# A change to a kernel

A Trainium2 kernel in raw Bass. Each change is traced through the code before it is run; then its result is given, and at the end why.

## The inputs

From the reference program:

~~~python
D_MODEL = 2048
BATCH = 1
SEQ = 256
DEPTH = 1
N_META = 16
EPS = 1e-6
HG_HEADS = 8
HG_KDIM = 128
HG_VDIM = 128
HG_WIDTH_K = HG_HEADS * HG_KDIM
HG_WIDTH_V = HG_HEADS * HG_VDIM
HG_CHUNK = 64
AT_HEADS = 8
AT_HDIM = 128
AT_WIDTH = AT_HEADS * AT_HDIM
IDX_HEADS = 16
IDX_HDIM = 64
IDX_TOPK_MAX = 256
Q_BLOCK = 128
D_FF = 5632
CONV_W = 3
IN_SIZES = (HG_WIDTH_K, HG_WIDTH_K, HG_WIDTH_V, HG_WIDTH_V,
            AT_WIDTH, AT_WIDTH, AT_WIDTH,
            IDX_HEADS * IDX_HDIM, IDX_HDIM, IDX_HEADS,
            D_MODEL, D_MODEL)
D_IN = sum(IN_SIZES)
kernel_name = "hgrn2_dsa_gated_hybrid_block"
_drawn_inputs = setup_inputs
def setup_inputs(seed: int = 0) -> dict:
    key = jax.random.key(seed)
    ks = jax.random.split(key, 20)
    nrm = jax.random.normal
    f32 = jnp.float32
    def gain(k, shape):
        return 1.0 + 0.02 * nrm(k, shape, f32)
    return {
        "x": nrm(ks[0], (BATCH, SEQ, D_MODEL), f32),
        "meta_tokens": nrm(ks[1], (N_META, D_MODEL), f32),
        "attn_norm_w": gain(ks[2], (DEPTH, D_MODEL)),
        "w_in": nrm(ks[3], (DEPTH, D_MODEL, D_IN), f32) * D_MODEL ** -0.5,
        "hgrn_lb_logits": 0.5 * nrm(ks[4], (DEPTH + 1, HG_WIDTH_K), f32),
        "hgrn_norm_w": gain(ks[5], (DEPTH, HG_VDIM)),
        "idx_k_norm_w": gain(ks[6], (DEPTH, IDX_HDIM)),
        "w_branch_hgrn": nrm(ks[7], (DEPTH, HG_WIDTH_V, D_MODEL), f32) * HG_WIDTH_V ** -0.5,
        "w_branch_dsa": nrm(ks[8], (DEPTH, AT_WIDTH, D_MODEL), f32) * AT_WIDTH ** -0.5,
        "w_out": nrm(ks[9], (DEPTH, D_MODEL, D_MODEL), f32) * D_MODEL ** -0.5,
        "ffn_norm_w": gain(ks[10], (DEPTH, D_MODEL)),
        "w_ffn_gate": nrm(ks[11], (DEPTH, D_MODEL, D_FF), f32) * D_MODEL ** -0.5,
        "w_ffn_up": nrm(ks[12], (DEPTH, D_MODEL, D_FF), f32) * D_MODEL ** -0.5,
        "ffn_conv_w": nrm(ks[13], (DEPTH, CONV_W, D_FF), f32) * CONV_W ** -0.5,
        "ffn_conv_b": 0.01 * nrm(ks[14], (DEPTH, D_FF), f32),
        "w_ffn_down": nrm(ks[15], (DEPTH, D_FF, D_MODEL), f32) * D_FF ** -0.5,
        "final_norm_w": gain(ks[16], (D_MODEL,)),
    }
def setup_inputs(seed=0):
    import zlib
    import numpy as np
    out = dict(_drawn_inputs(seed))
    spreads = {}
    factors = {'attn_norm_w': 2.87,
     'hgrn_lb_logits': 2.773,
     'hgrn_norm_w': 6.902,
     'idx_k_norm_w': 3.861,
     'ffn_norm_w': 3.937,
     'ffn_conv_b': 28.5,
     'final_norm_w': 8.42}
    for name, (base, spread) in spreads.items():
        noise = np.random.default_rng([zlib.crc32(name.encode()), seed]).standard_normal(out[name].shape)
        drawn = base * np.exp(spread * noise) if base else spread * noise
        out[name] = __import__('jax').numpy.asarray(drawn.astype(out[name].dtype))
    for name, factor in factors.items():
        out[name] = (out[name] * factor).astype(out[name].dtype)
    return out
~~~

## The kernel

This version passes the check below. Parts that the changes do not touch are left out, as marked.

~~~python
from contextlib import ExitStack
import concourse.bass as bass
from concourse import mybir
F32 = mybir.dt.float32
F32R = mybir.dt.float32r
ACT = mybir.ActivationFunctionType
ALU = mybir.AluOpType
AX = mybir.AxisListType
ds = bass.ds
P = 128
D = 2048
KT = D // P
META, SEQ = 16, 256
T = META + SEQ
T0 = META - 2
TQ = T - T0
HEADS = 8
# ... lines 18 to 20 left out
CH = 16
NC = T // CH
# ... lines 23 to 32 left out
U_GATE = U_QFI + 24
U_ATT = U_GATE + 32
U_G = U_ATT + 24
U_MERGE = U_G + 8
# ... lines 37 to 42 left out
C_HQ, C_HG, C_AQ, C_IQ, C_IK, C_IW, C_GA, C_GB = 0, 3072, 4096, 7168, 8192, 8256, 8272, 10320
# ... lines 44 to 46 left out
V_C2, V_FIN, V_C = 0, 44, 60
UPDATE_BANKS = (3, 4, 6, 7)
ZB = HEADS * T * 4
class Steps:
    def __init__(self, sem):
        self.sem, self.base, self.per, self.i, self.j = sem, 0, 0, None, 0
# ... lines 53 to 59 left out
    def link(self, eng, ins):
        ins.then_inc(self.sem, 1)
        self.j += 1
        eng.wait_ge(self.sem, self.value())
def hybrid_block(nc, x, meta_tokens, attn_norm_w, w_in, hgrn_lb_logits, hgrn_norm_w, idx_k_norm_w,
# ... lines 65 to 67 left out
    with ctx:
# ... lines 69 to 71 left out
        def at(name, offset, shape, dt=F32):
            size = 4
            for n in shape[1:]:
                size *= n
            assert offset + size <= SLAB, (name, offset + size)
            return nc.alloc_sbuf_tensor_at(name, shape, dt, offset=ORIGIN + offset, align_bytes=8)
# ... lines 78 to 87 left out
        R = [133120 + ZB * j for j in range(9)]
        BIAS = R[8]
        STG = BIAS + 2304
        CON = STG + 4112
# ... lines 92 to 97 left out
        band = at("band", R[3], [P, HEADS, T])
        band_rows = at("band_rows", R[6], [CH, HEADS, T])
# ... lines 100 to 110 left out
        diff = [at(f"diff{a}", R[5] + 2176 * a, [P, 2 * NC, CH]) for a in range(2)]
        pairs = [at(f"pairs{a}", R[5] + 4352 + 2176 * a, [P, 2 * NC, CH]) for a in range(2)]
        z_att = at("z_att", R[4], [P, 24, T])
# ... lines 114 to 120 stand in the diff
        qkv_st = at("qkv_st", STG, [P, 3, T])
        probs = at("probs", R[7], [P, 2, T])
        v_keys = at("v_keys", R[7] + 2176, [P, 3, P])
# ... lines 124 to 127 left out
        ya_hi = at("ya_hi", R[4], [P, HEADS, TQ], F32R)
        ya_lo = at("ya_lo", R[5], [P, HEADS, TQ], F32R)
# ... lines 130 to 132 left out
        yh_hi = at("yh_hi", R[0], [P, HEADS, TQ], F32R)
        yh_lo = at("yh_lo", R[1], [P, HEADS, TQ], F32R)
        gates = [at(f"gates{a}", R[6] + 2064 * a, [P, 2, TQ]) for a in range(4)]
        h_res = at("h_res", R[0], [P, KT, TQ])
        x_st = [at(f"x_st{a}", R[3] + 3072 * a, [P, 3, 256]) for a in range(2)]
        h_sq = at("h_sq", R[7], [P, TQ])
        ssq = at("ssq", R[7] + 1032, [P, TQ])
# ... lines 140 to 144 left out
        f_sq = [at(f"f_sq{a}", R[0] + 16512 + 2048 * a, [P, 2, SEQ]) for a in range(8)]
        f_rs = at("f_rs", R[0] + 16512 + 16384, [P, SEQ])
# ... lines 147 to 150 left out
        ones = at("ones", CON + 512, [P, P])
# ... lines 152 to 154 left out
        vec_c = at("vec_c", CON + 1888, [P, V_C])
        eps = at("eps", CON + 2144, [P, 1])
        spare = at("spare", CON + 2152, [P, 6])
# ... lines 158 to 162 left out
        ps = [ctx.enter_context(nc.psum_tensor(f"ps{i}", [P, 512], F32)) for i in range(8)]
        gate_spill = nc.dram_tensor("gate_spill", (P, 2 * KT, TQ), F32).ap()
        def sem(name):
            return ctx.enter_context(nc.semaphore(name))
        landed = [sem("landed0"), sem("landed1")]
        hi_ready = sem("hi_ready")
        lo_ready = sem("lo_ready")
        projected = sem("projected")
        z_free = sem("z_free")
        gates_free = sem("gates_free")
        merge_free = sem("merge_free")
# ... lines 174 to 210 left out
        band_taken = sem("band_taken")
# ... lines 212 to 216 left out
        spilled = [sem("spilled0"), sem("spilled1")]
        band_zeroed = sem("band_zeroed")
        band_spread = sem("band_spread")
        pads_zeroed = sem("pads_zeroed")
        staged = sem("staged")
        turned = sem("turned")
        tok_copied = sem("tok_copied")
        step_done = sem("step_done")
        state_ready = sem("state_ready")
# ... lines 226 to 236 left out
        ya_ready = sem("ya_ready")
# ... lines 238 to 245 left out
        yh_ready = sem("yh_ready")
# ... lines 247 to 254 left out
        ssq_ready = sem("ssq_ready")
        ssq_sum = sem("ssq_sum")
# ... lines 257 to 260 left out
        conv_ready = sem("conv_ready")
        silu_ready = sem("silu_ready")
        hid_ready = sem("hid_ready")
# ... lines 264 to 270 stand in the diff
        f_turned = sem("f_turned")
        f_copied = sem("f_copied")
        stored = sem("stored")
# ... lines 274 to 276 left out
        w_cols = w_in[0].rearrange("(k p) n -> p k n", p=P)
# ... lines 278 to 288 left out
        def _(sp):
            sp.dma_start(x_tok[0][0:META, :], meta_tokens).then_inc(x_in[0], 16)
            for t in range(2):
                sp.dma_start(x_tok[1 + t][:], x_rows[:, t, :]).then_inc(x_in[1 + t], 16)
# ... lines 293 to 296 left out
            for tile, row, src, n in rows:
                sp.dma_start(vec_rows[row:row + n, tile, :],
                             src.rearrange("a (r c) -> (a r) c", c=P)).then_inc(vec_in, 16)
# ... lines 300 to 304 left out
            def load(p, slot, source, guarded=True):
                if guarded:
                    sp.wait_ge(lo_ready, 2 * p - 2)
                sp.dma_start(raw[slot][:], source).then_inc(landed[slot], 16)
            def columns(first, count, source, c0):
                with sp.Fori(0, count // 2) as i:
                    for b in range(2):
                        load(2 * i + (first + b), (first + b) % 2, source[:, :, ds(512 * i + (c0 + 256 * b), 256)])
            load(0, 0, w_cols[:, :, C_IQ:C_IQ + 256], False)
            load(1, 1, w_cols[:, :, C_IQ + 256:C_IQ + 512], False)
            columns(2, 2, w_cols, C_IQ + 512)
            p = U_KI // 2
            sp.wait_ge(lo_ready, 2 * p - 2)
            for c, src, n in ((0, C_IK, 64), (64, C_IK, 64), (128, C_IW, 16)):
# ... lines 319 to 325 stand in the diff
                    p = U_MERGE // 2 + b
                    sp.wait_ge(lo_ready, 4 * i + (2 * p - 2))
                    for branch, src in ((0, bh_cols), (1, bd_cols)):
                        sp.dma_start(raw_b[p % 2][:, branch, :, :], src[:, :, ds(512 * i + 256 * b, 256)])\
                          .then_inc(landed[p % 2], 16)
            columns(U_OUT // 2, 8, wo_cols, 0)
            for half, (u_ff, u_down) in enumerate(((U_FF, U_DOWN), (U_FF2, U_DOWN2))):
                with sp.Fori(0, FH // 2) as i:
# ... lines 334 to 336 left out
                def down(p, slot, row):
                    sp.wait_ge(lo_ready, 2 * p - 2)
                    sp.dma_start(raw_d[slot], wd_rows[:, row, :]).then_inc(landed[slot], 16)
                first = u_down // 2
# ... lines 341 to 344 left out
            for j in range(4):
                for t in range(2):
                    sp.wait_ge(f_copied, 2 * j + t + 1)
                    cols = slice(512 * j, 512 * j + 512)
                    sp.dma_start(out[0, P * t:P * t + P, cols], out_tok[:, t, cols]).then_inc(stored, 16)
            sp.wait_ge(stored, 8 * 16)
        @block.gpsimd
        def _(pool):
            steps = Steps(pool_step)
            for tile in (ident, bias2, onehot):
                pool.memset(tile[:], 0.0).then_inc(pool_step, 1)
            pool.memset(ones[:], 1.0).then_inc(consts, 1)
# ... lines 357 to 379 left out
            for t in range(2):
                pool.wait_ge(chosen, t + 1)
                pool.affine_select(out=bias[:, t, :], in_=bias[:, t, :], compare_op=ALU.is_ge, fill=-BIG,
# ... lines 383 to 390 stand in the diff
            pool.wait_ge(prep_done, 4)
            def stage(c, slot):
# ... lines 393 to 398 stand in the diff
                pool.tensor_copy(a_st[slot][:], band[:, :, tok]).then_inc(staged, 1)
            for c in range(2):
                stage(c, c)
            with pool.Fori(1, 8) as i:
# ... lines 403 to 405 left out
            pool.wait_ge(step_done, 2 * (NC - 1) - 2)
# ... lines 407 to 411 left out
            pool.wait_ge(step_done, 2 * NC)
# ... lines 413 to 417 left out
            def gate_pair(n, slot):
                pool.dma_start(gates[slot][:], gate_spill[:, :, :].rearrange("p (g k) t -> p g k t", g=2)
                               [:, :, n, :]).then_inc(gate_in[slot], 16)
# ... lines 421 to 429 left out
            def x_panel(slot, cols):
                pool.dma_start(x_st[slot][:, 1:3, :], x_rows[:, :, cols]).then_inc(x_st_in[slot], 16)
                pool.dma_start(x_st[slot][0:META, 0, :], meta_tokens[:, cols]).then_inc(x_st_in[slot], 16)
# ... lines 433 to 444 stand in the diff
                x_panel(b, slice(256 * b, 256 * b + 256))
            with pool.Fori(0, 3) as i:
                steps.enter(i, 8)
                for b in range(2):
                    pool.wait_ge(xt_turned, 4 * i + (2 * b + 2))
                    x_panel(b, ds(512 * i + (512 + 256 * b), 256))
                    for a in range(2):
# ... lines 452 to 465 stand in the diff
            def products(acc, s, ks, mov_hi, mov_lo, wk=None, first=0, last=KT - 1):
                for k in ks:
                    mm(acc, w_hi[s][:, k, :], mov_hi(k), start=(k == first), stop=False)
                    mm(acc, w_hi[s][:, k, :], mov_lo(k), start=False, stop=False)
                    ins = mm(acc, w_lo[s][:, k, :], mov_hi(k), start=False, stop=(k == last))
                return ins
            def tokens(t0, hi=u_hi, lo=u_lo, end=T):
                return lambda k: hi[:, k, t0:end], lambda k: lo[:, k, t0:end]
            def project(n, s, bank, t0, parts=((0, KT),), between=()):
                pe.wait_ge(lo_ready, n + 1)
                for q, (a, b) in enumerate(parts):
                    ins = products(ps[bank][:, 0:T - t0], s, range(a, b), *tokens(t0))
                    if q == len(parts) - 1:
                        ins.then_inc(projected, 1)
# ... lines 480 to 488 left out
            def first_units(n, ks):
                for k in ks:
                    pe.wait_ge(lo_ready, n + 1)
                    pe.wait_ge(ul_ready, k + 1)
                    ins = products(ps[n][:, 0:TQ], n, (k,), *tokens(T0))
                    if k == KT - 1:
                        ins.then_inc(projected, 1)
            beside = {9: (0, 0, 4), 10: (0, 4, 5), 11: (0, 5, 6), 12: (0, 6, 7), 13: (0, 7, 8), 14: (1, 0, 4),
                      15: (1, 4, 8)}
            for k in range(KT):
                if k >= 6:
                    pe.wait_ge(ul_ready, k - 5)
                bank, cols = ps[2 + k % 6], slice(P * k, P * k + P)
# ... lines 502 to 516 left out
            def key_squares():
                pe.wait_ge(key_sq, 1)
                mm(ps[2][:, 0:T], ones[:], k_sq[:], start=True, stop=True).then_inc(key_sum, 1)
# ... lines 520 to 544 left out
            with pe.Fori(0, 4) as i:
                for u in range(8):
# ... lines 547 to 549 left out
                    if u == 0:
                        pe.wait_ge(band_taken, i + 1)
                    for s in (2 * u, 2 * u + 1):
                        pe.wait_ge(pair_ready, 16 * i + (s + 1))
                        for a in range(2):
                            o = ps[2 + a][0:CH, 0:T].rearrange("p (c t) -> p c t", t=CH)[:, :, s:CH]
# ... lines 556 to 573 stand in the diff
                    ins = mm(o[:, CH * j:CH * j + CH], state[:, h0 + j, :], q_st[slot][:, h0 + j, :],
                             start=False, stop=True, skip_group_check=True)
                if update:
                    for j in range(4):
                        tok = slice(32 * j, 32 * j + CH)
                        ins = mm(ps[UPDATE_BANKS[j]][:, 0:P], kv_tok[tok, 0, :], kv_tok[tok, 1, :],
                                 start=True, stop=True)
                ins.then_inc(step_done, 1)
# ... lines 582 to 586 left out
            with pe.Fori(0, 2) as i:
                for u in range(12):
                    n = U_ATT + u
                    pe.wait_ge(z_free, 12 * i + (n - 32 + 1))
                    cuts, jobs = [0], []
                    for j, (t_turn, t_step) in enumerate(when[u % 3]):
                        kk, slot, h0, st = half_chunk(i, 4 * (u // 3) + u % 3 + j)
                        cuts += [t_turn, t_step]
                        jobs += [lambda a=(slot, h0, st): turn(*a), lambda a=(kk, slot, h0, st): step(*a)]
# ... lines 596 to 604 stand in the diff
                    pe.wait_ge(o_std, h - 5)
                mm(ps[2 + h % 6][:, 0:TQ], ones[:], o_sq[:, h, :], start=True, stop=True).then_inc(o_sum, 1)
            pe.wait_ge(o_std, HEADS)
            with pe.Fori(0, 2) as i:
                for u in range(4):
# ... lines 610 to 627 left out
                    def values(i=i, u=u):
                        pe.wait_ge(p_copied, 8 * i + 2 * (u + 1))
                        pe.wait_ge(ya_ready, 4 * i + (u + 1))
                        mm(ps[2][:, 0:TQ], v_keys[0:CH, 0, :], p_meta[:], start=True, stop=False)
                        mm(ps[2][:, 2:TQ], v_keys[:, 1, :], p_keys[:, 0, :], start=False, stop=False)
                        mm(ps[2][:, 2:TQ], v_keys[:, 2, :], p_keys[:, 1, :], start=False, stop=True)\
                            .then_inc(pv_done, 1)
# ... lines 635 to 656 stand in the diff
                for u in range(4):
                    n = U_OUT + u
                    if u % 2 == 0:
                        pe.wait_ge(x_st_in[u // 2], 32 * i + 32)
                    pe.wait_ge(out_free, 4 * i + (u + 1))
                    bank = 4 + u % 2
                    for t in range(2):
                        nc.tensor.transpose(ps[bank][:, META + P * t:META + P * t + P],
                                            x_st[u // 2][:, 1 + t, P * (u % 2):P * (u % 2) + P], ident[:])
                    nc.tensor.transpose(ps[bank][:, 0:META], x_st[u // 2][0:META, 0, P * (u % 2):P * (u % 2) + P],
                                        ident[0:META, 0:META]).then_inc(xt_turned, 1)
                    pe.wait_ge(lo_ready, 4 * i + (n + 1))
                    for k in range(KT):
                        if u == 0 and k >= 14:
                            pe.wait_ge(m_ready, k + 1)
# ... lines 672 to 678 stand in the diff
                    ins = products(ps[4 * half + u][:, 0:cols], (u_ff + u) % 4, ks, *tokens(t0, m_hi, m_lo, TQ))
                    if ks[-1] == KT - 1:
                        ins.then_inc(projected, 1)
                if half == 0:
                    pe.wait_ge(out_free, 18)
                    pe.wait_ge(lo_ready, u_ff + 3)
                    for k in range(KT):
# ... lines 686 to 688 left out
                    pe.wait_ge(lo_ready, u_ff + 4)
# ... lines 690 to 692 left out
                with pe.Fori(1 - half, FH // 2) as i:
                    for u in range(4):
                        pe.wait_ge(lo_ready, 4 * i + (u_ff + u + 1))
                        pe.wait_ge(ff_taken, 4 * i + (2 * FH * half + u + 1))
                        gate_up(u, range(KT))
                def down(n, s, u, tile, half=half):
                    pe.wait_ge(lo_ready, n + 1)
                    first = isinstance(tile, int) and tile == 0
# ... lines 701 to 712 left out
                    ins.then_inc(projected, 1)
# ... lines 714 to 718 left out
                down(u_down + 1, (u_down + 1) % 4, 1, 0)
                pe.wait_ge(hidl_ready, FH * (half + 1))
                with pe.Fori(0, 5) as i:
# ... lines 722 to 736 stand in the diff
                                                  h_res[:, k, 2 + P * t:2 + P * t + P], ident[:])
                    ins.then_inc(f_turned, 1)
        @block.scalar
        def _(act):
# ... lines 741 to 743 left out
            def round_unit(n, m, landed_at):
                if m > 3:
                    act.wait_ge(projected, n - 3)
# ... lines 747 to 779 left out
            activation(spare[:, 0:1], eps[:], ACT.Sqrt).then_inc(gates_free, 2)
            activation(spare[:, 1:2], eps[:], ACT.Copy).then_inc(relu_done, 4)
# ... lines 782 to 789 left out
            activation(x_tok[2][:], x_tok[2][:], ACT.Copy, scale=rstat[:, 2:3]).then_inc(x_normed, 1)
# ... lines 791 to 831 left out
            def gate_unit(i, u, split):
# ... lines 833 to 847 left out
                if u >= 2:
                    act.wait_ge(spilled[b], 64 * i + 16 * (u // 2))
                act.wait_ge(projected, 8 * i + (U_GATE + u + 1))
                activation(gate_st[b][:], ps[(U_GATE + u) % 2][:, 0:TQ], ACT.Copy).then_inc(gates_free, 1)
                act.wait_ge(gates_free, 8 * i + (u + 3))
                act.dma_start(gate_spill[:, ds(8 * i + u, 1), :].rearrange("p a t -> p (a t)"), gate_st[b][:])\
                    .then_inc(spilled[b], 16)
                if u == 7:
# ... lines 856 to 867 stand in the diff
            def att_unit(i, u, split):
                k = 4 * (u // 3) + u % 3
                if u % 3 == 2:
                    copy_tok(16 * i + k)
                    split()
                    copy_tok(16 * i + (k + 1))
                else:
# ... lines 875 to 886 stand in the diff
                act.wait_ge(o_sum, h + 1)
                activation(o_rs[:, h, :], ps[2 + h % 6][:, 0:TQ], ACT.Sqrt, bias=eps[:], scale=1.0 / P)\
                    .then_inc(o_std, 1)
            def head_unit(i, u, split):
                h1 = 4 * i + (u + 1)
                act.wait_ge(v_turned, h1)
                activation(v_keys[0:CH, 0, :], ps[6][0:CH, 0:P], ACT.Copy).then_inc(v_copied, 1)
                activation(v_keys[:, 1:3, :], ps[6][:, P:3 * P].rearrange("p (a b) -> p a b", a=2), ACT.Copy)\
# ... lines 895 to 903 left out
                activation(p_keys[:].rearrange("p a b -> p (a b)"), ps[6][:], ACT.Copy).then_inc(p_copied, 1)
                activation(p_meta[:], ps[7][0:CH, 0:TQ], ACT.Copy).then_inc(p_copied, 1)
# ... lines 906 to 910 left out
            act.wait_ge(z_free, U_MERGE - 32 + 2)
            for h in range(HEADS + 1):
                if h < HEADS:
                    activation(z_g[:, h, :], z_g[:, h, :], ACT.Silu).then_inc(g_ready, 1)
                if h:
                    act.wait_ge(o_gated, h)
                    activation(yh_hi[:, h - 1, :], z_v[:, h - 1, T0:T], ACT.Copy).then_inc(yh_hi_ready, 1)
# ... lines 918 to 927 left out
            def out_unit(i, u, split):
                act.wait_ge(xt_turned, 4 * i + (u + 1))
                settle()
                activation(h_res[:, ds(4 * i + u, 1), :].rearrange("p a t -> p (a t)"), ps[4 + u % 2][:, T0:T],
                           ACT.Copy).then_inc(xt_ready, 1)
                split()
            loop(U_OUT, 4, 4, out_unit, early=1)
            act.wait_ge(ssq_sum, 1)
            activation(h_rs[:], ps[6][:, 0:TQ], ACT.Sqrt, bias=eps[:], scale=1.0 / D).then_inc(h_std, 1)
            for k in range(KT):
                act.wait_ge(u2_ready, k + 1)
                activation(m_hi[:, k, :], u_tmp[k % 4][:], ACT.Copy).then_inc(u2h_ready, 1)
# ... lines 940 to 956 left out
            for b in range(8):
                act.wait_ge(down_added, 8 + b + 1)
                act_in = h_res[:].rearrange("p (g u) t -> p u g t", u=2)[:, b // 4, 2 * (b % 4):2 * (b % 4) + 2, 2:TQ]
                activation(f_sq[b][:], act_in, ACT.Square).then_inc(f_sq_ready, 1)
            act.wait_ge(f_sum, 1)
            activation(f_rs[:], ps[0][:, 0:SEQ], ACT.Sqrt, bias=eps[:], scale=1.0 / D).then_inc(f_std, 1)
            for j in range(4):
                for t in range(2):
                    act.wait_ge(f_turned, 2 * j + t + 1)
                    activation(out_tok[:, t, 512 * j:512 * j + 512], ps[2 * j + t][:], ACT.Copy).then_inc(f_copied, 1)
        @block.vector
        def _(dve):
            v = nc.vector
            steps = Steps(dve_step)
            link = lambda ins: steps.link(dve, ins)
            def rest(n, m):
                dve.wait_ge(hi_ready, n + 1)
                v.tensor_tensor(w_lo[m % 4][:], raw[(m // 2) % 2][:, :, P * (m % 2):P * (m % 2) + P],
                                w_hi[m % 4][:].bitcast(F32), ALU.subtract).then_inc(lo_ready, 1)
# ... lines 976 to 1028 left out
            v.tensor_scalar(iw_tok[:].rearrange("p a b -> p (a b)"), ps[6][:, 0:32],
                            (IDXH ** -0.5) * (64 ** -0.5), None, ALU.mult).then_inc(key_ready, 1)
            ahead(9, 9)
            dve.wait_ge(key_ready, 2)
            with dve.Fori(0, 4) as i:
                for u in range(4):
# ... lines 1035 to 1037 left out
                    for t in range(2):
                        ins = v.scalar_tensor_tensor(score[t][:], relu[u % 2][t][:],
# ... lines 1040 to 1042 left out
                    dve.wait_ge(projected, 4 * i + (m + 1))
# ... lines 1044 to 1049 left out
            for u in range(8):
# ... lines 1051 to 1053 left out
                if u < 4:
                    top_keys(u // 2, 4)
                    if u % 2:
                        t = u // 2
                        link(v.tensor_scalar(bias[:, t, :], score[t][:], TAKEN, BIG, ALU.is_equal, ALU.mult))
                        v.tensor_scalar(bias[:, t, :], bias[:, t, :], -BIG, None, ALU.add).then_inc(chosen, 1)
# ... lines 1060 to 1072 left out
                dve.wait_ge(projected, m + 1)
# ... lines 1074 to 1082 left out
            with dve.Fori(0, 4) as i:
                steps.enter(i, 17)
                for u in range(8):
# ... lines 1086 to 1088 left out
                    for s in (2 * u, 2 * u + 1):
# ... lines 1090 to 1095 left out
                        v.tensor_tensor(pairs[s % 2][:, :, s:CH], diff[s % 2][:, :, s:CH],
                                        zf(z_q, i)[:, :, s:CH], ALU.mult).then_inc(pair_ready, 1)
# ... lines 1098 to 1107 left out
                v.tensor_tensor(zf(z_q, i), zf(z_q, i), diff[0][:], ALU.mult)
                dve.wait_ge(prep_x, 2 * i + 2)
                v.tensor_tensor(zf(z_k, i), zf(z_k, i), diff[1][:], ALU.mult).then_inc(prep_done, 1)
                dve.wait_ge(prep_done, i + 1)
                dve.wait_ge(band_used, 16 * i + 16)
                for a in range(2):
                    ins = v.tensor_copy(band_rows[:, ds(2 * i + a, 1), :].rearrange("p a t -> p (a t)"),
                                        ps[2 + a][0:CH, 0:T])
# ... lines 1116 to 1125 stand in the diff
                s = state[:, h0:h0 + 4, :]
                link(v.tensor_tensor(s, s, decay[:, h0:h0 + 4, ds(c, 1)].to_broadcast([P, 4, P]), ALU.mult))
                for j in range(4):
                    ins = v.tensor_tensor(state[:, h0 + j, :], ps[UPDATE_BANKS[j]][:, 0:P], state[:, h0 + j, :], ALU.add)
                ins.then_inc(state_ready, 1)
            with dve.Fori(0, 2) as i:
                steps.enter(i, 16)
                for u in range(12):
                    m = U_ATT + u
                    k = 4 * (u // 3) + u % 3
                    ahead(12 * i + m, m)
                    advance(16 * i + k, 8 * i + k // 2, 4 * (k % 2))
                    dve.wait_ge(projected, 12 * i + (m + 1))
                    v.tensor_copy(z_att[:, ds(12 * i + u, 1), :].rearrange("p a t -> p (a t)"), ps[m % 2][:, 0:T])\
                        .then_inc(z_free, 1)
# ... lines 1141 to 1148 stand in the diff
            for h in range(4):
                dve.wait_ge(o_std, h + 1)
                v.reciprocal(o_rs[:, h, :], o_rs[:, h, :]).then_inc(o_rsqrt, 1)
# ... lines 1152 to 1154 left out
            with dve.Fori(0, 2) as i:
                steps.enter(i, 16)
                for u in range(4):
# ... lines 1158 to 1165 left out
                    v.tensor_scalar(stat[:, 0:3], stat[:, 0:3], -1.0, None, ALU.mult).then_inc(max_ready, 1)
# ... lines 1167 to 1172 left out
                    v.tensor_scalar(probs2[:], probs2[:], stat[0:2, 10:11], None, ALU.mult).then_inc(p_ready, 1)
# ... lines 1174 to 1179 left out
                    dve.wait_ge(projected, 4 * i + (m + 1))
# ... lines 1181 to 1183 left out
                    v.tensor_tensor(ya_lo[:, h, :].rearrange("p a t -> p (a t)"), ps[2][:, 0:TQ],
                                    ya_hi[:, h, :].rearrange("p a t -> p (a t)").bitcast(F32), ALU.subtract)\
                        .then_inc(ya_ready, 1)
            steps.leave(2)
            dve.wait_ge(o_normed, HEADS)
            for h in range(HEADS + 1):
                if h < HEADS:
                    o = z_v[:, h, T0:T]
                    dve.wait_ge(g_ready, h + 1)
                    v.tensor_tensor(o, o, z_g[:, h, :], ALU.mult).then_inc(o_gated, 1)
                if h:
                    dve.wait_ge(yh_hi_ready, h)
                    v.tensor_tensor(yh_lo[:, h - 1, :], z_v[:, h - 1, T0:T], yh_hi[:, h - 1, :].bitcast(F32),
                                    ALU.subtract).then_inc(yh_ready, 1)
            ahead(U_MERGE, U_MERGE)
            with dve.Fori(0, 4) as i:
                for u in range(4):
                    m = U_MERGE + u
                    dve.wait_ge(projected, 4 * i + (m + 1))
                    dve.wait_ge(gate_sig, 4 * i + (u + 1))
                    bank = 2 * (u % 2)
                    v.tensor_tensor(gates[u][:, 0, :], ps[bank][:, 0:TQ], gates[u][:, 0, :], ALU.mult)
                    v.tensor_tensor(gates[u][:, 1, :], ps[bank + 1][:, 0:TQ], gates[u][:, 1, :], ALU.mult)\
                        .then_inc(merge_free, 1)
                    dve.wait_ge(merge_free, 4 * i + (u + 3))
# ... lines 1209 to 1216 left out
            with dve.Fori(0, 4) as i:
                for u in range(4):
                    m = U_OUT + u
                    dve.wait_ge(projected, 4 * i + (m + 1))
                    dve.wait_ge(xt_ready, 4 * i + (u + 1))
                    h = h_res[:, ds(4 * i + u, 1), :].rearrange("p a t -> p (a t)")
                    v.tensor_tensor(h, ps[u % 2][:, 0:TQ], h, ALU.add).then_inc(out_free, 1)
# ... lines 1224 to 1227 left out
            for k in range(KT + 2):
                if k >= 4 and k < KT:
                    dve.wait_ge(u2l_ready, k - 3)
                if k < KT:
                    v.scalar_tensor_tensor(u_tmp[k % 4][:], h_res[:, k, :], vec_a[:, V_FFN + k:V_FFN + k + 1], h_rs[:],
                                           ALU.mult, ALU.mult).then_inc(u2_ready, 1)
# ... lines 1234 to 1237 left out
            for half, (u_ff, u_down) in enumerate(((U_FF, U_DOWN), (U_FF2, U_DOWN2))):
                if half == 1:
                    ahead(u_ff, u_ff)
                with dve.Fori(0, FH // 2) as i:
# ... lines 1242 to 1248 left out
                    for u in range(4):
# ... lines 1250 to 1252 left out
                        dve.wait_ge(projected, 4 * i + (m + 1))
                        if u < 2:
                            tap = lambda vec, c: vec[:, ds(2 * i + (c + FH * half + u), 1)]
                            c = conv[u][:]
                            bank = ps[4 * half + u]
# ... lines 1258 to 1262 left out
                        else:
                            c = conv[u - 2][:]
                            dve.wait_ge(silu_ready, 2 * i + (FH * half + u - 1))
                            v.tensor_tensor(c, ps[4 * half + u][:, 0:SEQ], c, ALU.mult).then_inc(ff_taken, 1)
# ... lines 1267 to 1275 left out
                for b in range(8):
                    if b == 4:
                        ahead(u_down + FH - 1, u_down + FH - 1)
                    if b % 4 == 0:
                        dve.wait_ge(projected, u_down + FH - 1 + b // 4)
                    h = h_res[:].rearrange("p (g u) t -> p u g t", u=2)[:, b // 4, 2 * (b % 4):2 * (b % 4) + 2, 2:TQ]
# ... lines 1282 to 1289 stand in the diff
        'w_branch_hgrn', 'w_branch_dsa', 'w_out', 'ffn_norm_w', 'w_ffn_gate', 'w_ffn_up',
        'ffn_conv_w', 'ffn_conv_b', 'w_ffn_down', 'final_norm_w']
def kernel(**inputs):
# ... lines 1293 to 1305 left out
~~~

## The check

Each version is built for the chip and then run in the instruction-level simulator with its race detector on. The run must end, and the outputs must be finite and agree with the reference within bounds. A version can fail by a data race, a semaphore race, a deadlock, NaN or inf, wrong values, a read of memory that it has not written, or a refusal by the build. The simulator fills memory that was never written with NaN and refuses most reads of bytes that still belong to an earlier tile. The race detector takes semaphore waits and drains, with what follows from them, as order. Queue order serves between TensorE's matmuls and transposes, except in the row-tile case below; on another engine it does not order a compute instruction's write after an earlier compute instruction's read, whatever the distance. It also counts as data races, when nothing orders them, two engines on one PSUM bank and 32-partition quadrant, reads included; two matmuls from different row tiles of one tiling mode into one bank and quadrant; and two Pool instructions in which different Q7 cores both read or both write the same 16 partitions, the cores being counted from each operand's start partition. A wait on an engine's compute instruction covers its earlier compute instructions. Most reads of SBUF or PSUM bytes last written under another tensor's name are refused, padding included.

## Change 1, to the kernel above

~~~diff
--- before.py
+++ after.py
@@ -114,7 +114,8 @@
         state = at("state", R[7], [P, HEADS, P])
         kv_tok = at("kv_tok", R[7] + 4096, [P, 2, P])
         iq_st = [at(f"iq_st{a}", STG + 1024 * a, [P, SEQ]) for a in range(2)]
-        gate_st = [at(f"gate_st{a}", STG + 1032 * a, [P, TQ]) for a in range(2)]
+        gate_st = [at(f"gate_st{a}", R[7] + 5120 + 1032 * a, [P, TQ]) for a in range(2)]
+        kv_tok2 = at("kv_tok2", R[7] + 7184, [P, 2, P])
         kv_st = [at(f"kv_st{a}", STG + 2048 * a, [P, 2, HEADS, 32]) for a in range(2)]
         q_st = [at(f"q_st{a}", R[7] + 5120 + 1024 * a, [P, HEADS, CH]) for a in range(2)]
         a_st = [at(f"a_st{a}", R[7] + 5632 + 1024 * a, [P, HEADS, CH]) for a in range(2)]
@@ -264,7 +265,8 @@
         hidh_ready = sem("hidh_ready")
         hidl_ready = sem("hidl_ready")
         f_sq_ready = sem("f_sq_ready")
-        f_half = sem("f_half")
+        f_rs_ready = sem("f_rs_ready")
+        f_pool_ready = sem("f_pool_ready")
         f_sum = sem("f_sum")
         f_std = sem("f_std")
         f_ready = sem("f_ready")
@@ -319,7 +321,15 @@
                 sp.dma_start(raw[p % 2][:, :, c:c + n], w_cols[:, :, src:src + n]).then_inc(landed[p % 2], 16)
             columns(U_QFI // 2, 12, w_cols, C_HQ)
             columns(U_GATE // 2, 16, w_cols, C_GA)
-            columns(U_ATT // 2, 12, w_cols, C_AQ)
+            for b in range(2):
+                load(U_ATT // 2 + b, (U_ATT // 2 + b) % 2, w_cols[:, :, C_AQ + 256 * b:C_AQ + 256 * b + 256])
+            sp.wait_ge(band_zeroed, 1)
+            sp.wait_ge(band_taken, 5)
+            for j in range(4):
+                sp.dma_start(band[32 * j:32 * j + CH, :, :].rearrange("s (a j) t -> s j a t", j=4)[:, j, :, :],
+                             band_rows[:].rearrange("s (a j) t -> s j a t", j=4)[:, j, :, :])\
+                    .then_inc(band_spread, 16)
+            columns(U_ATT // 2 + 2, 10, w_cols, C_AQ + 512)
             columns(U_G // 2, 4, w_cols, C_HG)
             with sp.Fori(0, 4) as i:
                 for b in range(2):
@@ -383,8 +393,6 @@
                                    base=META + P * t, pattern=[[-1, T]], channel_multiplier=1)\
                     .then_inc(bias_ready, 1)
             pool.memset(band[:], 0.0).then_inc(band_zeroed, 1)
-            pool.wait_ge(spilled[0], 16 * 16)
-            pool.wait_ge(spilled[1], 16 * 16)
             for tile in kv_st:
                 pool.memset(tile[:], 0.0).then_inc(pads_zeroed, 1)
             pool.wait_ge(pads_zeroed, 2)
@@ -393,6 +401,9 @@
                 tok = ds(c * CH, CH)
                 pool.tensor_copy(kv_st[slot][:, 0, :, 0:CH], z_k[:, :, tok]).then_inc(staged, 1)
                 pool.tensor_copy(kv_st[slot][:, 1, :, 0:CH], z_v[:, :, tok]).then_inc(staged, 1)
+                if isinstance(c, int) and c == 0:
+                    pool.wait_ge(spilled[0], 16 * 16)
+                    pool.wait_ge(spilled[1], 16 * 16)
                 pool.tensor_copy(q_st[slot][:], z_q[:, :, tok]).then_inc(staged, 1)
                 if isinstance(c, int) and c == 0:
                     pool.wait_ge(band_spread, 64)
@@ -433,12 +444,12 @@
             def squares(n, tile, last=False):
                 pool.wait_ge(out_free, n + 3)
                 src = h_res[:, tile, :].rearrange("p a t -> p (a t)")
-                steps.link(pool, pool.tensor_tensor(h_sq[:], src, src, ALU.mult))
-                ins = pool.tensor_tensor(ssq[:], ssq[:], h_sq[:], ALU.add)
+                ins = pool.tensor_tensor(h_sq[:], src, src, ALU.mult)
                 if last:
                     ins.then_inc(ssq_ready, 1)
                 else:
                     steps.link(pool, ins)
+                    steps.link(pool, pool.tensor_tensor(ssq[:], ssq[:], h_sq[:], ALU.add))
             pool.wait_ge(o_gated, HEADS)
             steps.link(pool, pool.memset(ssq[:], 0.0))
             for b in range(2):
@@ -452,14 +463,14 @@
                         squares(4 * i + (2 * b + a), ds(4 * i + (2 * b + a), 1))
             steps.leave(3)
             for n in range(12, 16):
+                if n == 15:
+                    pool.tensor_copy(spare[:, 5:6], ssq[:, 0:1]).then_inc(ssq_ready, 1)
                 squares(n, slice(n, n + 1), n == 15)
-            pool.wait_ge(f_sq_ready, 1)
-            for b in range(1, 4):
-                pool.wait_ge(f_sq_ready, b + 1)
-                ins = pool.tensor_tensor(f_sq[0][:], f_sq[0][:], f_sq[b][:], ALU.add)
-                if b < 3:
-                    steps.link(pool, ins)
-            ins.then_inc(f_half, 1)
+            pool.wait_ge(f_rs_ready, 1)
+            for k in range(12, KT):
+                steps.link(pool, pool.tensor_scalar(h_res[:, k, 2:TQ], h_res[:, k, 2:TQ],
+                                                    vec_c[:, V_FIN + k:V_FIN + k + 1], None, ALU.mult))
+                pool.tensor_tensor(h_res[:, k, 2:TQ], h_res[:, k, 2:TQ], f_rs[:], ALU.mult).then_inc(f_pool_ready, 1)
         @block.tensor
         def _(pe):
             mm = nc.tensor.matmul
@@ -556,18 +567,18 @@
                             r = pairs[s % 2][:, NC * a:NC * a + NC, s:CH]
                             ins = mm(o, onehot[:, 15 - s:31 - s], r, start=(s == 0), stop=(s == CH - 1))
                         ins.then_inc(band_used, 1)
-            def turn(slot, h0, st):
+            def turn(slot, h0, st, col=0):
                 pe.wait_ge(staged, st - 2)
                 pe.wait_ge(band_taken, 5)
                 for n in range(2):
-                    ins = nc.tensor.transpose(ps[2][:, P * n:P * n + P],
+                    ins = nc.tensor.transpose(ps[2][:, P * (n + col):P * (n + col) + P],
                                               kv_st[slot][:, n, h0:h0 + 4, :].rearrange("p h t -> p (h t)"), ident[:])
                 ins.then_inc(turned, 1)
-            def step(k, slot, h0, st, update=True):
+            def step(k, slot, h0, st, update=True, kv_tok=kv_tok, o_bank=5):
                 pe.wait_ge(staged, st)
                 pe.wait_ge(tok_copied, k + 1)
-                pe.wait_ge(state_ready, k + 2)
-                o = ps[5][:, 0:4 * CH]
+                pe.wait_ge(state_ready, min(k, 32) + 2 if isinstance(k, int) else k + 2)
+                o = ps[o_bank][:, 0:4 * CH]
                 mm(o, kv_tok[:, 1, :], a_st[slot][:, h0:h0 + 4, :].rearrange("p h t -> p (h t)"),
                    start=True, stop=False, skip_group_check=True)
                 for j in range(4):
@@ -596,9 +607,10 @@
                     if cuts[-1] < KT:
                         cuts.append(KT)
                     project(12 * i + n, n % 4, n % 2, 0, tuple(zip(cuts, cuts[1:])), jobs)
-            for k in (32, 33):
-                turn(0, 4 * (k % 2), 4 * NC)
-                step(k, 0, 4 * (k % 2), 4 * NC, False)
+            turn(0, 0, 4 * NC)
+            turn(0, 4, 4 * NC, 2)
+            step(32, 0, 0, 4 * NC, False)
+            step(33, 0, 4, 4 * NC, False, kv_tok2, 3)
             pe.wait_ge(o_sq_ready, 2)
             for h in range(HEADS):
                 if h >= 6:
@@ -635,22 +647,40 @@
                     n = U_G + u
                     pe.wait_ge(z_free, 4 * i + (n - 32 + 1))
                     project(4 * i + n, n % 4, n % 2, T0, ((0, 13), (13, KT)), (turn_p, values))
+            def attention_part(n, u):
+                products(ps[2 * (u % 2) + 1][:, 0:TQ], n % 4, range(8, 15), lambda k: ya_hi[:, k - 8, :],
+                         lambda k: ya_lo[:, k - 8, :], first=8)
+                if n == U_MERGE:
+                    pe.wait_ge(ya_ready, 9)
+                products(ps[2 * (u % 2) + 1][:, 0:TQ], n % 4, (15,), lambda k: ya_hi[:, k - 8, :],
+                         lambda k: ya_lo[:, k - 8, :], first=8)
+            def hgrn_part(n, u):
+                for k in range(8):
+                    if n == U_MERGE:
+                        pe.wait_ge(yh_ready, k + 1)
+                    ins = products(ps[2 * (u % 2)][:, 0:TQ], n % 4, (k,), lambda k: yh_hi[:, k, :],
+                                   lambda k: yh_lo[:, k, :], last=7)
+                ins.then_inc(projected, 1)
             pe.wait_ge(z_free, U_MERGE - 32 + 2)
-            pe.wait_ge(ya_ready, 9)
-            with pe.Fori(0, 4) as i:
+            pe.wait_ge(ya_ready, 8)
+            pe.wait_ge(lo_ready, U_MERGE + 1)
+            attention_part(U_MERGE, 0)
+            pe.wait_ge(lo_ready, U_MERGE + 2)
+            attention_part(U_MERGE + 1, 1)
+            hgrn_part(U_MERGE, 0)
+            hgrn_part(U_MERGE + 1, 1)
+            for n in (U_MERGE + 2, U_MERGE + 3):
+                pe.wait_ge(lo_ready, n + 1)
+                pe.wait_ge(merge_free, n - U_MERGE + 1)
+                attention_part(n, n - U_MERGE)
+                hgrn_part(n, n - U_MERGE)
+            with pe.Fori(0, 3) as i:
                 for u in range(4):
-                    n = U_MERGE + u
+                    n = U_MERGE + 4 + u
                     pe.wait_ge(lo_ready, 4 * i + (n + 1))
-                    pe.wait_ge(merge_free, 4 * i + (u + 1))
-                    s, bank = n % 4, 2 * (u % 2)
-                    products(ps[bank + 1][:, 0:TQ], s, range(8, 16), lambda k: ya_hi[:, k - 8, :],
-                             lambda k: ya_lo[:, k - 8, :], first=8, last=15)
-                    for k in range(8):
-                        if u == 0:
-                            pe.wait_ge(yh_ready, k + 1)
-                        ins = products(ps[bank][:, 0:TQ], s, (k,), lambda k: yh_hi[:, k, :],
-                                       lambda k: yh_lo[:, k, :], last=7)
-                    ins.then_inc(projected, 1)
+                    pe.wait_ge(merge_free, 4 * i + (u + 5))
+                    attention_part(n, u)
+                    hgrn_part(n, u)
             pe.wait_ge(merge_free, 17)
             pe.wait_ge(m_ready, 14)
             with pe.Fori(0, 4) as i:
@@ -672,7 +702,9 @@
                         ins = products(ps[u % 2][:, 0:TQ], n % 4, (k,), lambda k: m_hi[:, k, :], lambda k: m_lo[:, k, :])
                     ins.then_inc(projected, 1)
             pe.wait_ge(ssq_ready, 1)
-            mm(ps[6][:, 0:TQ], ones[:], ssq[:], start=True, stop=True).then_inc(ssq_sum, 1)
+            mm(ps[6][:, 0:TQ], ones[:], ssq[:], start=True, stop=False)
+            pe.wait_ge(ssq_ready, 2)
+            mm(ps[6][:, 0:TQ], ones[:], h_sq[:], start=False, stop=True).then_inc(ssq_sum, 1)
             for half, (u_ff, u_down) in enumerate(((U_FF, U_DOWN), (U_FF2, U_DOWN2))):
                 def gate_up(u, ks, half=half, u_ff=u_ff):
                     t0, cols = (0, TQ) if u < 2 else (2, SEQ)
@@ -722,15 +754,16 @@
                     for u in range(4):
                         n = u_down + 2 + u
                         down(4 * i + n, n % 4, u % 2, 4 * i + (2 + 2 * (u // 2)))
-            pe.wait_ge(f_half, 1)
-            for b in (0, 4, 5, 6, 7):
-                if b:
-                    pe.wait_ge(f_sq_ready, b + 1)
+            for b in range(8):
+                pe.wait_ge(f_sq_ready, b + 1)
                 for a in range(2):
                     ins = mm(ps[0][:, 0:SEQ], ones[:], f_sq[b][:, a, :], start=(b + a == 0), stop=(b + a == 8))
             ins.then_inc(f_sum, 1)
             for j in range(4):
-                pe.wait_ge(f_ready, 4 * (j + 1))
+                if j < 3:
+                    pe.wait_ge(f_ready, 4 * (j + 1))
+                else:
+                    pe.wait_ge(f_pool_ready, 4)
                 for t in range(2):
                     for k in range(4 * j, 4 * j + 4):
                         ins = nc.tensor.transpose(ps[2 * j + t][:, P * (k % 4):P * (k % 4) + P],
@@ -856,12 +889,6 @@
                     for q in range(2):
                         act.wait_ge(spilled[q], 64 * i + 64)
             loop(U_GATE, 8, 4, gate_unit)
-            act.wait_ge(band_zeroed, 1)
-            act.wait_ge(band_taken, 5)
-            for j in range(4):
-                act.dma_start(band[32 * j:32 * j + CH, :, :].rearrange("s (a j) t -> s j a t", j=4)[:, j, :, :],
-                              band_rows[:].rearrange("s (a j) t -> s j a t", j=4)[:, j, :, :])\
-                    .then_inc(band_spread, 16)
             def copy_tok(k):
                 act.wait_ge(turned, k + 1)
                 activation(kv_tok[:].rearrange("p a b -> p (a b)"), ps[2][:, 0:2 * P], ACT.Copy).then_inc(tok_copied, 1)
@@ -875,12 +902,14 @@
                     split()
                     copy_tok(16 * i + k)
             loop(U_ATT, 12, 2, att_unit)
+            edge = T - CH
+            act.wait_ge(turned, 34)
+            copy_tok(32)
+            activation(kv_tok2[:].rearrange("p a b -> p (a b)"), ps[2][:, 2 * P:4 * P], ACT.Copy)\
+                .then_inc(tok_copied, 1)
             act.wait_ge(staged, 4 * NC)
             act.wait_ge(state_ready, 2 * (NC - 1) + 2)
-            edge = T - CH
-            copy_tok(32)
             activation(o_sq[:, :, 0:edge - T0], z_v[:, :, T0:edge], ACT.Square).then_inc(o_sq_ready, 1)
-            copy_tok(33)
             act.wait_ge(state_ready, 2 * NC + 2)
             activation(o_sq[:, :, edge - T0:TQ], z_v[:, :, edge:T], ACT.Square).then_inc(o_sq_ready, 1)
             for h in range(HEADS):
@@ -1116,10 +1145,10 @@
                 ins.then_inc(band_taken, 1)
             steps.leave(4)
             v.memset(state[:], 0.0).then_inc(state_ready, 2)
-            def advance(k, c, h0, update=True):
+            def advance(k, c, h0, update=True, o_bank=5):
                 dve.wait_ge(step_done, k + 1)
                 o = v.tensor_copy(z_v[:, h0:h0 + 4, ds(c * CH, CH)],
-                                  ps[5][:, 0:4 * CH].rearrange("p (h t) -> p h t", h=4))
+                                  ps[o_bank][:, 0:4 * CH].rearrange("p (h t) -> p h t", h=4))
                 if not update:
                     o.then_inc(state_ready, 1)
                     return
@@ -1141,8 +1170,8 @@
                     if u % 3 == 2:
                         advance(16 * i + k + 1, 8 * i + (k + 1) // 2, 4 * ((k + 1) % 2))
             steps.leave(2)
-            for k in (32, 33):
-                advance(k, 16, 4 * (k % 2), False)
+            advance(32, 16, 0, False)
+            advance(33, 16, 4, False, 3)
             dve.wait_ge(bias_ready, 2)
             link(v.memset(stat[:], 1.0))
             v.memset(stat[:, 3:4], 0.0).then_inc(ya_ready, 1)
@@ -1282,8 +1311,9 @@
                     bank = ps[(b + 4 * (half + 1)) % 8]
                     v.tensor_tensor(h, bank[:].rearrange("p (g t) -> p g t", g=2), h, ALU.add).then_inc(down_added, 1)
             dve.wait_ge(f_std, 1)
-            link(v.reciprocal(f_rs[:], f_rs[:]))
-            for k in range(KT):
+            v.reciprocal(f_rs[:], f_rs[:]).then_inc(f_rs_ready, 1)
+            dve.wait_ge(f_rs_ready, 1)
+            for k in range(12):
                 v.scalar_tensor_tensor(h_res[:, k, 2:TQ], h_res[:, k, 2:TQ], vec_c[:, V_FIN + k:V_FIN + k + 1],
                                        f_rs[:], ALU.mult, ALU.mult).then_inc(f_ready, 1)
 _INS = ['x', 'meta_tokens', 'attn_norm_w', 'w_in', 'hgrn_lb_logits', 'hgrn_norm_w', 'idx_k_norm_w',
~~~

### Trace

1. Hunks in order.
- `gate_st` moves from STG to R[7]+5120; `kv_tok2` is new at R[7]+7184.
- `f_half` is replaced by `f_rs_ready` and `f_pool_ready`.
- The four band DMAs move from ACT to SP, between the second and third ATT loads.
- Pool's `spilled` waits move from before the `kv_st` memset to before the first `q_st` copy.
- `squares`: the last square stays in `h_sq`, and a copy into `spare[:, 5:6]` signals `ssq`.
- Pool drops the `f_sq` sums and scales `h_res` rows 12 to 15.
- Of the tail steps 32 and 33, step 33 now uses bank 2 columns 256:512, `kv_tok2` and output bank 3.
- MERGE is peeled into `attention_part` and `hgrn_part`.
- The `ssq` reduction becomes two matmuls, and the final reduction takes eight `f_sq` tiles.
- ACT and DVE tails follow suit.

2. Bytes. ZB is 8*272*4 = 8704. `gate_st` takes 5120..6152 and 6152..7184, and `kv_tok2` takes 7184..8208, so all fit R[7]. State is 0..4096 and `kv_tok` 4096..5120. `q_st` (5120, 6144) and `a_st` (5632, 6656) overlap `gate_st`. Can Pool overwrite a gate that is still being spilled? In `stage(0, 0)` the waits `spilled[0]` and `spilled[1]` >= 256 precede the first `q_st` copy. 32 gate units give 16 DMAs per slot, 16*16 = 256, the full count. `stage(1, 1)` follows them. `q_st` and `a_st` are written whole before PE reads them. Other tenants of R[7] in the gate phase stand in left-out lines.

3. `kv_st` no longer aliases `gate_st`, so its memset may run earlier. Could it hit `iq_st`, also at STG? Pool has waited `chosen` >= 2. That comes from DVE after all scores, which come from the relu tiles, which need the index matmuls that read `iq_st`. Those reads are therefore over. The copies of `z_k` and `z_v` still follow `prep_done` >= 4.

4. Band spread on SP. Can `sp.wait_ge(band_taken, 5)` block weights that DVE needs to reach 5? Units U_ATT to U_ATT+3 are requested beforehand. `round_unit` waits `projected, n - 3`, so unit U_ATT+4 cannot be rounded before unit U_ATT is projected, which is past the gate phase. `band_taken` is incremented inside the DVE gate loop, so no cycle arises. `band_zeroed` comes from Pool, before its `prep_done` wait. The remaining `columns(U_ATT // 2 + 2, 10, w_cols, C_AQ + 512)` keeps slot parity and covers the remaining ten pairs. Four DMAs give 64, matching Pool's wait.

5. Tail of the recurrence. Turn 32 overwrites bank 2 after step 31, which waited `tok_copied` 32, so the previous copy is done. Both turns fill columns 0:256 and 256:512. ACT waits `turned` 34 before reading bank 2, so ACT does not read while PE writes. That wait also covers step 31's reads of `kv_tok`. Copies yield `tok_copied` 33 and 34.

6. Step 33 now waits `state_ready` min(33, 32)+2 = 34. The memset gives 2 and advances 0 to 31 give 32 more, so 34 means all updates are finished. Is bank 3 free? It is `UPDATE_BANKS[0]`, last read by advance 31, covered by 34. Bank 5 is read by advance 32 while PE writes bank 3, which is a different bank. The later `o_sum` matmul into bank 3 (h = 1) follows `o_sq_ready` 2, hence `state_ready` 36, hence advance 33. The last chunk of `z_v` is overwritten only after step 32, which waited `staged` 68. This closes.

7. MERGE accumulation. `attention_part` runs k = 8..14 with start at 8, then k = 15 with stop from the default `last=KT - 1`. `ya_ready` starts at 1 from the `stat` memset, so 8 covers heads 0..6, exactly k-8 = 0..6, and 9 covers head 7. Before 9, only bank 1 is written; head 7's values sit in bank 2. Banks 3, 0 and 2 are written after the wait for 9.

8. Deadlock question: PE waits `lo_ready, U_MERGE + 2` before `hgrn_part(U_MERGE, 0)` gives `projected`. DVE must therefore produce unit U_MERGE+1 before its merge loop, whose first wait is `projected`. The body of `ahead` is left out. `ahead(9, 9)` comes after `iw_tok`, formed from the C_IW columns at offset 128 of the U_KI pair, that is from the pair's second unit. With 1024 index columns U_KI is 8, so unit 9 is already consumed there and the call reaches at least unit 10. Likewise unit U_MERGE+1 is reached at the latest by `ahead(U_MERGE, U_MERGE)` after the yh loop, and that loop with the wait just before it waits only on `g_ready`, `o_normed` and `yh_hi_ready`. Rounding U_MERGE+1 needs `projected` U_MERGE-2, already met. No cycle is visible.

9. `merge_free`: DVE waits u+3 just after unit u's increment, so the initial value is 2. Units U_MERGE+2 and +3 wait 3 and 4, meaning units 0 and 1 have freed banks 0/1 and 2/3. In the loop, unit 4 waits 5 (unit 2 done) and unit 15 waits 16 (unit 13 done). `yh_ready` is met in the first `hgrn_part`, and later parts follow it on PE.

10. `squares`. Each non-last call links twice, so four calls give 8, as `steps.enter(i, 8)` says. For n = 15 the copy follows the linked addition of n = 14, so `ssq_ready` 1 means squares 0..14 are summed. The multiply then overwrites `h_sq` after its last reader was waited for, and makes 2. PE reads `ssq` at 1 and `h_sq` at 2, with start then stop in bank 6. Whether column 5 of `spare` has another user is left out. All these Pool operands start at partition 0, so each core keeps its own 16 partitions, as the Trainium skill's GPSIMD Engine Reference page describes.

11. Final reduction. Only b = 7, a = 1 reaches b+a == 8, so one stop. Bank 0 was read by DVE at b = 0 with half 1, since (0+8)%8 = 0; `f_sq_ready` 1 follows `down_added` 9, which follows that read.

12. Final scaling. `f_rs_ready` 1 follows reciprocal, `f_std`, `f_sum` and all `f_sq` reads of `h_res`. Pool then owns rows 12..15 and DVE rows 0..11; `f_rs` and `vec_c` are only read. Between Pool's scalar multiply and its in-place multiply a link waits. DVE waits its own `f_rs_ready` before reading `f_rs`. `f_ready` reaches 12, which serves j = 0..2, and j = 3 waits `f_pool_ready` 4. The operands are SBUF fp32, so the ban on PSUM for GPSIMD does not apply.

13. No printed line yields a fault. The riskiest new access is step 33's write into bank 3, closed by `state_ready` 34. The early MERGE wait is next, supported by `ahead(9, 9)`. The residual risk is an unseen tenant of R[7] or use of `spare`. The forecast is a pass.

Verdict before the run: it passes the check (chance of passing: 80 in 100).

### Result

The version passed the check.

## Why change 1 passed

A near version failed with a data race:

~~~text
PsumBankConflict: PSUM bank conflict (core 0): Activation READ(ps2) and the earlier PE WRITE(ps2) both use PSUM bank 2, partitions 0-31, and nothing orders them: the earlier instruction is PE instruction #4890 and engine Activation is only synchronized with PE instructions through #4888.
Prior Instruction I-3554 :  PE Matmult out=[dt.float32@ps2_set+384:[[512, 128], [1, 128]]] in=[dt.float32@ident_149_set:[[128, 128], [1, 128]], dt.float32@kv_st0_99_set+384:[[512, 128], [1, 128]]] start_tensor_calc=True stop_tensor_calc=True is_transpose=True tile_size=(128, 128) tile_position=(0, 0)  update:S[turned]++1
[cut]
~~~

From that version to this one:

~~~diff
--- before.py
+++ after.py
@@ -904,6 +904,6 @@
             loop(U_ATT, 12, 2, att_unit)
             edge = T - CH
+            act.wait_ge(turned, 34)
             copy_tok(32)
-            act.wait_ge(turned, 34)
             activation(kv_tok2[:].rearrange("p a b -> p (a b)"), ps[2][:, 2 * P:4 * P], ACT.Copy)\
                 .then_inc(tok_copied, 1)
~~~

One place that a small reordering breaks is PSUM bank 2 in the recurrence tail. Change 1 lets PE issue `turn(0, 0, 4 * NC)` and `turn(0, 4, 4 * NC, 2)` back to back: the first fills columns 0:256, the second 256:512. ACT copies the first half while nothing makes PE hold back the second turn. `copy_tok(32)` by itself waits only `turned` 33, the first turn.

`act.wait_ge(turned, 34)`, placed before it, makes ACT wait for both turns. The near version has the same wait after `copy_tok(32)`. Its message names a PE transpose at `ps2_set+384`: column P * (1 + 2), the last transpose of the second turn (`kv_st0` offset 256 + 128 = 384). ACT was synchronized only through #4888, the last transpose of the first turn, two before #4890.

The columns are disjoint, yet the check's rule counts two engines on one bank and 32-partition quadrant, reads included; the Trainium skill's PSUM page says the chip raises an error there too.

The other end holds as well: `step(33, ...)` waits `tok_copied` 34, so both copies end before PE writes bank 2 again for `o_sum`.

The trace in hindsight. The forecast was right. Step 5 decided it: it reads `turned` 34 as the wait that keeps ACT off bank 2 while PE writes, and the near run confirms that. Step 13 ranked step 33's write into bank 3, closed by `state_ready` 34, as the riskiest new access; the near run shows the bank 2 order to be a line the version depends on. Step 8 rested on the left-out body of `ahead`, and steps 2 and 10 left open other tenants of R[7] and column 5 of `spare`. The pass settles these for the simulator only.

To carry over. When two PE writes into different columns of one PSUM bank are issued together, check that the other engine's first read waits for the last write, not just for the columns it reads.
